# A change to a kernel

A Trainium2 kernel in raw Bass. Each change is traced through the code before it is run; then its result is given, and at the end why.

## The inputs

From the reference program:

~~~python
D_MODEL = 1024
BATCH = 1
SEQ = 512
DEPTH = 2
N_MIXERS = 2
N_SUBLAYERS = 3
ATTN_HEADS = 8
ATTN_HEAD_DIM = D_MODEL // (2 * ATTN_HEADS)
ATTN_V_DIM = 2 * ATTN_HEAD_DIM
Q_BLOCK = 128
NUM_BUCKETS = 32
MAX_DISTANCE = 128
HGRN_EXPAND = 128
HGRN_HEADS = D_MODEL // HGRN_EXPAND
HGRN_FORGET_DIM = HGRN_HEADS * HGRN_EXPAND
HGRN_HEAD_V = D_MODEL // HGRN_HEADS
HGRN_CHUNK = 64
D_FF = 2816
N_ATTN_LAYERS = (DEPTH + 1) // 2
N_HGRN_LAYERS = DEPTH // 2
EPS = 1e-6
DEPTH_2 = 1
GLA_HEADS = 4
GLA_DK = 48
GLA_DV = 96
GLA_GATE_RANK = 16
GLA_GATE_NORM = 16.0
GLA_CHUNK = 64
DSA_HEADS = 6
DSA_DH = 64
IDX_HEADS = 4
IDX_DIM = 32
TOPK_MAX = 256
QUERY_BLOCK = 128
POOL_GROUPS = 4
POOL_GC = 64
POOL_WINDOWS = (2, 4, 8, 16)
REL_BUCKETS = 32
REL_MAX_DIST = 128
GLA_W = GLA_HEADS * GLA_DV
DSA_W = DSA_HEADS * DSA_DH
POOL_W = POOL_GROUPS * POOL_GC
D_MIX = GLA_W + DSA_W + POOL_W
IN_COLS = sum(IN_SIZES)
_drawn_inputs = setup_inputs
def setup_inputs(seed=0):
    out = dict(first_inputs(seed))
    for name, value in second_inputs(seed + 1).items():
        if name != "x":
            out[name + "_2"] = value
    return out
def setup_inputs(seed=0):
    import zlib
    import numpy as np
    out = dict(_drawn_inputs(seed))
    spreads = {}
    factors = {'norm_g': 4.046,
     'attn_q_gain': 8.0,
     'attn_k_gain': 8.0,
     'attn_subln_gain': 8.0,
     'hgrn_out_gain': 25.08,
     'gla_gate_b_2': 18.137,
     'gla_norm_g_2': 22.685,
     'rel_bias_2': 64.0,
     'pool_scale_2': 18.654,
     'norm_g_2': 3.616,
     'gla_gate_w2_2': 3.954}
    for name, (base, spread) in spreads.items():
        noise = np.random.default_rng([zlib.crc32(name.encode()), seed]).standard_normal(out[name].shape)
        drawn = base * np.exp(spread * noise) if base else spread * noise
        out[name] = jnp.asarray(drawn.astype(out[name].dtype))
    for name, factor in factors.items():
        out[name] = (out[name] * factor).astype(out[name].dtype)
    return out
~~~

## The kernel

This version passes the check below. Parts that the changes do not touch are left out, as marked.

~~~python
from contextlib import ExitStack
import concourse.bass as bass
from concourse import mybir
P = 128
T = 512
D = 1024
KD = D // P
TT = T // P
FF = 2816
KF = FF // P
KH = KF // 2
SLOT = KH * P
# ... lines 13 to 66 left out
for _name, _n in (("F0", UP + DOWN), ("QKV", 24), ("WO", KD), ("F1", UP + DOWN), ("F2", UP + DOWN), ("HIN", 32),
                  ("HO", KD), ("F3", UP + DOWN), ("P2", len(SECOND)), ("OUT", KD)):
# ... lines 69 to 71 left out
def tiles_of(n):
    for f in ("F0", "F1", "F2", "F3"):
# ... lines 74 to 78 left out
        self.eng, self.own, self.count, self.last, self.i, self.per = eng, own, {}, None, None, {}
# ... lines 80 to 83 left out
        self.last = sem
# ... lines 85 to 106 left out
def program(nc, x, c, ada_w, ada_b, norm_g, ffn_w_in, ffn_w_down, attn_w_qkv, attn_w_o, attn_q_gain,
# ... lines 108 to 111 left out
    with ctx:
# ... lines 113 to 117 left out
        h_hi = sb("h_hi", [P, KD, T], F32R)
        h_lo = sb("h_lo", [P, KD, T], F32R)
        raw = sb("raw", [P, 4, SLOT])
        w_hi = sb("w_hi", [P, 2, SLOT], F32R)
# ... lines 122 to 218 left out
        B = [ctx.enter_context(nc.psum_tensor(f"bank{i}", [P, T], F32)) for i in range(8)]
# ... lines 220 to 224 left out
        hi_ready = sem("hi_ready")
        lo_ready = sem("lo_ready")
        used = sem("used")
# ... lines 228 to 365 left out
        FFN = (("F0", 0, 0, 2, 7), ("F1", 0, 1, 9, 9), ("F2", 1, 0, 0, 0), ("F3", 1, 1, 0, 0))
        def landings(n):
            total = 0
            for m in range(n % 4, n + 1, 4):
                if m >= FIRST["OUT"]:
                    total += 2
                elif m >= FIRST["P2"]:
# ... lines 373 to 384 left out
        def final_turn(pe, j):
# ... lines 386 to 388 left out
            for t in range(TT):
                s = slice(t * P, (t + 1) * P)
                bank = B[4] if j == KD - 1 and t % 2 else B[2 + j % 2]
                last = nc.tensor.transpose(bank[:, s], tmp[:, j % 2, s], ident[:, :])
# ... lines 393 to 459 left out
        def sibling(h, v, side):
            nb = T >> (v + 1)
            half = totals(h, v).rearrange("p (b two) -> p b two", two=2)[:, :, side:side + 1]
            return half.broadcast_to((P, nb, 1 << v))
# ... lines 464 to 483 left out
        NEXT = ("F0", "QKV", "F1", "F2", "HIN", "F3", "P2")
# ... lines 485 to 497 left out
        def w_place(n, a, b):
            if n in IN_H:
                x = 2 * IN_H[n]
                return tuple(half[:, x:x + 2, :].rearrange("p a n -> p (a n)")[:, a:b] for half in (h_hi, h_lo))
            return w_hi[:, n % 2, a:b], w_lo[:, n % 2, a:b]
        def weights_pe(pe, n, k, i=None):
            if n in HALVED and i is None:
                if k == 0:
                    pe.wait_ge(half_lo, HALVED[n] + 1)
                elif k == KD // 2:
                    pe.wait_ge(lo_ready, n + 1)
            elif k == 0:
                pe.wait_ge(lo_ready, plus(i, 4, n + 1))
        def split_hi(act, line, n, i=None):
            if n >= BLOCKS:
                return
            k = tiles_of(n)
            base = landings(n)
            if n in HALVED:
                act.wait_ge(used, n - 1)
                line(nc.scalar.activation(w_hi[:, n % 2, HALF:KD * P], raw[:, n % 4, HALF:KD * P], ACT.Copy), hi_ready)
                return
            act.wait_ge(landed[n % 4], plus(i, 16, base))
            if n in IN_H:
                act.wait_ge(used, FIRST["WO"])
            elif n - 2 in IN_H:
                act.wait_ge(used, n - 3)
            elif n >= 2:
                act.wait_ge(used, plus(i, 4, n - 1))
            if k == 9:
                line(nc.scalar.activation(w_hi[0:GV, n % 2, 0:GH * P], raw[0:GV, n % 4, 0:GH * P], ACT.Copy))
                line(nc.scalar.activation(w_hi[:, n % 2, GH * P:9 * P], raw[:, n % 4, GH * P:9 * P], ACT.Copy), hi_ready)
            else:
                line(nc.scalar.activation(w_place(n, 0, k * P)[0], raw[:, n % 4, 0:k * P], ACT.Copy), hi_ready)
        def split_lo(dve, line, n, i=None):
            if n >= BLOCKS:
                return
            k = tiles_of(n)
            dve.wait_ge(hi_ready, plus(i, 4, n + 1))
            if n in HALVED:
                line(nc.vector.tensor_tensor(w_lo[:, n % 2, HALF:KD * P], raw[:, n % 4, HALF:KD * P],
                                             w_hi[:, n % 2, HALF:KD * P].bitcast(F32), ALU.subtract), lo_ready)
                return
            if k == 9:
                line(nc.vector.tensor_tensor(w_lo[0:GV, n % 2, 0:GH * P], raw[0:GV, n % 4, 0:GH * P],
                                             w_hi[0:GV, n % 2, 0:GH * P].bitcast(F32), ALU.subtract))
                line(nc.vector.tensor_tensor(w_lo[:, n % 2, GH * P:9 * P], raw[:, n % 4, GH * P:9 * P],
                                             w_hi[:, n % 2, GH * P:9 * P].bitcast(F32), ALU.subtract), lo_ready)
            else:
                hi, lo = w_place(n, 0, k * P)
                line(nc.vector.tensor_tensor(lo, raw[:, n % 4, 0:k * P], hi.bitcast(F32), ALU.subtract), lo_ready)
        def back_bank(n, j):
            return B[j] if n in IN_H else B[j % 2]
        def residual_dve(dve, line, n, j, i=None):
            jj = plus(i, 2, j)
            dve.wait_ge(used, plus(i, 4, n + 1))
            bank = back_bank(n, j)
            xj = xT[:, bass.ds(jj, 1), :].rearrange("p a n -> p (a n)") if i is not None else xT[:, j, :]
            gc = gate_col[:, bass.ds(jj, 1)] if i is not None else gate_col[:, j:j + 1]
            line(nc.vector.scalar_tensor_tensor(out=xj, in0=bank[:, :], scalar=gc, in1=xj,
                                                op0=ALU.mult, op1=ALU.add), x_ready)
            if n >= FIRST["OUT"]:
                final_gain_dve(dve, line, j)
            if j == KD - 1:
                split_lo(dve, line, n + 2)
                line.settle()
                return
            dve.wait_ge(sq_ready, line.value(x_ready))
            line(nc.vector.tensor_tensor(sumsq[:, :], sumsq[:, :], sq[:, :], ALU.add), sum_ready)
        def residual_act(act, line, n, count, j, i=None):
            jj = plus(i, 2, j)
            if j == KD - 1:
                nc.scalar.preload_act_table_set("natural_log_exp_and_others")
                split_hi(act, line, n + 2)
            act.wait_ge(x_ready, plus(i, 2, count))
            xj = xT[:, bass.ds(jj, 1), :].rearrange("p a n -> p (a n)") if i is not None else xT[:, j, :]
            line(nc.scalar.activation(sq[:, :], xj, ACT.Square), sq_ready)
        def product(pe, n, out_ap, xs, i=None, waits=None, rows_of=None):
            last = None
            for k, (xh, xl) in enumerate(xs):
                weights_pe(pe, n, k, i)
                if waits:
                    pe.wait_ge(waits[0], waits[1] + k)
                r = rows_of[k] if rows_of else P
                wh, wl = (w[0:r] for w in w_place(n, k * P, (k + 1) * P))
                end = k == len(xs) - 1
                nc.tensor.matmul(out_ap, wh, xh, start=(k == 0), stop=False)
                nc.tensor.matmul(out_ap, wh, xl, start=False, stop=False)
# ... lines 586 to 591 stand in the diff
            for k, (xh, xl) in enumerate(H_TILES):
                pe.wait_ge(hhi_ready, KD * m + k + 1)
                for b in range(2):
                    s = (n + b) % 2
                    nc.tensor.matmul(banks[b][:, :], w_hi[:, s, k * P:(k + 1) * P], xh, start=(k == 0), stop=False)
                    nc.tensor.matmul(banks[b][:, :], w_lo[:, s, k * P:(k + 1) * P], xh, start=False, stop=False)
                pe.wait_ge(h_ready, KD * m + k + 1)
                for b in range(2):
                    s = (n + b) % 2
                    last = nc.tensor.matmul(banks[b][:, :], w_hi[:, s, k * P:(k + 1) * P], xl, start=False,
                                            stop=(k == KD - 1))
                    if k == KD - 1:
                        last.then_inc(used, 1)
                    elif k == KD // 2 - 1 and b == 0:
                        last.then_inc(half_used, 1)
        def product_part(pe, n, bank, part, waits=None):
            for k in range(4 * part, 4 * part + 4):
                weights_pe(pe, n, k)
                if waits:
                    pe.wait_ge(waits[0], waits[1] + k)
                xh, xl = H_TILES[k]
                wh, wl = w_hi[:, n % 2, k * P:(k + 1) * P], w_lo[:, n % 2, k * P:(k + 1) * P]
                nc.tensor.matmul(bank[:, :], wh, xh, start=(k == 0), stop=False)
                nc.tensor.matmul(bank[:, :], wh, xl, start=False, stop=False)
                last = nc.tensor.matmul(bank[:, :], wl, xh, start=False, stop=(k == KD - 1))
            if part == 1:
                last.then_inc(used, 1)
        def product_rows(pe, n, bank, width=P, waits=None):
            weights_pe(pe, n, 0)
            weights_pe(pe, n, KD // 2)
            last = None
            for t in range(TT):
                o = bank[:, t * width:(t + 1) * width]
                for k in range(KD):
                    xh, xl = h_hi[:, k, t * P:(t + 1) * P], h_lo[:, k, t * P:(t + 1) * P]
                    wh = w_hi[:, n % 2, k * P:k * P + width]
                    wl = w_lo[:, n % 2, k * P:k * P + width]
                    nc.tensor.matmul(o, xh, wh, start=(k == 0), stop=False)
                    nc.tensor.matmul(o, xl, wh, start=False, stop=False)
                    last = nc.tensor.matmul(o, xh, wl, start=False, stop=(k == KD - 1))
            last.then_inc(used, 1)
        def idle_turns(count):
            for _ in range(count):
                nc.tensor.matmul(B[7][:, 0:P], ones[:, :], ones[:, :], start=True, stop=True)
        def norm_pe(pe, m):
            pe.wait_ge(sum_ready, (KD - 1) * m)
            nc.tensor.matmul(B[5][:, :], ones[:, :], sumsq[:, :], start=True, stop=False)
            idle_turns(4)
            pe.wait_ge(sq_ready, KD * (m + 1))
            nc.tensor.matmul(B[5][:, :], ones[:, :], sq[:, :], start=False, stop=True).then_inc(rms_ps, 1)
            idle_turns(14)
        def first_norm_pe(pe):
            pe.wait_ge(diag_ready, TT)
            for t in range(TT):
                s = slice(t * P, (t + 1) * P)
                last = nc.tensor.matmul(B[5][:, s], ones[:, :], tmp[:, 2, s], start=True, stop=True)
            last.then_inc(rms_ps, 1)
        def norm_root_act(act, line, m):
            act.wait_ge(rms_ps, m + 1)
            line(nc.scalar.activation(lnt[:, :], B[5][:, :], ACT.Ln, bias=eps_c, scale=1.0 / D))
            line.settle()
            line(nc.scalar.activation(rstd[:, :], lnt[:, :], ACT.Exp, scale=-0.5), rstd_ready)
        def norm_act(act, line, m, after):
            if m:
                norm_root_act(act, line, m)
            for j in range(KD):
                act.wait_ge(t_ready, KD * m + j + 1)
                if m == 0:
                    act.wait_ge(shift_ready, 1)
                shift = mod[:, 24 * m + j:24 * m + j + 1] if m < 6 else small[:, 7:8]
                line(nc.scalar.activation(h_hi[:, j, :], tmp[:, j % 4, :], ACT.Identity, bias=shift), hhi_ready)
                if j == 5:
                    first_half_hi(act, line, m)
            if after:
                nc.scalar.preload_act_table(after)
        def norm_dve(dve, line, m):
            if m == 0:
                first_scale_dve(dve, line, 0)
                dve.wait_ge(shift_ready, 1)
            elif m < 6:
                line(nc.vector.tensor_scalar(scale_col[:, :], mod[:, 24 * m + 8:24 * m + 16], 1.0, None, ALU.add))
                line(nc.vector.tensor_scalar(gate_col[:, :], mod[:, 24 * m + 16:24 * m + 24],
                                             1.0 if m % 3 == 1 else 0.5, None, ALU.mult))
                line.settle()
                line(nc.vector.tensor_tensor(scale_col[:, :], scale_col[:, :], cols[:, 0, 8 * m:8 * m + 8], ALU.mult))
            else:
                line(nc.vector.tensor_copy(scale_col[:, :], cols[:, 0, 8 * m:8 * m + 8]))
                line(nc.vector.memset(gate_col[:, :], 1.0))
            if m:
                dve.wait_ge(rms_ps, m + 1)
                line(nc.vector.memset(sumsq[:, :], 0.0))
                line.settle()
            dve.wait_ge(rstd_ready, m + 1)
            def lower(j):
                dve.wait_ge(hhi_ready, KD * m + j + 1)
                shift = mod[:, 24 * m + j:24 * m + j + 1] if m < 6 else small[:, 7:8]
                line(nc.vector.scalar_tensor_tensor(out=h_lo[:, j, :], in0=tmp[:, j % 4, :], scalar=shift,
                                                    in1=h_hi[:, j, :].bitcast(F32), op0=ALU.add,
                                                    op1=ALU.subtract), h_ready)
            for j in range(KD):
                if j >= 4:
                    dve.wait_ge(h_ready, KD * m + j - 3)
                if m == 0 and j == SCALE_COLS[1][0]:
                    first_scale_dve(dve, line, 1)
                line(nc.vector.scalar_tensor_tensor(out=tmp[:, j % 4, :], in0=xT[:, j, :],
                                                    scalar=scale_col[:, j:j + 1], in1=rstd[:, :],
                                                    op0=ALU.mult, op1=ALU.mult), t_ready)
                if j:
                    lower(j - 1)
            lower(KD - 1)
            first_half_lo(dve, line, m)
        NORM_OF = {"F0": 0, "QKV": 1, "F1": 2, "F2": 3, "HIN": 4, "F3": 5, "P2": 6}
        RES_OF = {"F0": 1, "WO": 2, "F1": 3, "F2": 4, "HO": 5, "F3": 6, "OUT": 7}
        def ffn_pe(pe, name, fidx, q0, parts):
            n0 = FIRST[name]
            def up(n, i, m):
                for s in range(2):
                    pe.wait_ge(g_ready, plus(i, 2, 1 + KF * fidx + 2 * m + s))
                    if m == s == 0:
# ... lines 711 to 717 stand in the diff
            if parts:
                ada_quads_pe(pe, q0, parts)
            pe.wait_ge(g_ready, 1 + KF * (fidx + 1))
            xb = KD * RES_OF[name]
            with pe.Fori(0, KD // 2) as i:
                for s in range(2):
                    pe.wait_ge(x_ready, plus(i, 2, xb + s - 1))
                    bank = B[s][:, :]
                    for b in range(2):
                        n = n0 + UP + 2 * s + b
                        pe.wait_ge(lo_ready, plus(i, 4, n + 1))
                        for k in range(KH):
                            f = b * KH + k
                            if f == KF - 1 and s == 0:
                                pe.wait_ge(g_ready, 2 + KF * (fidx + 1))
                            wh, wl = w_hi[:, n % 2, k * P:(k + 1) * P], w_lo[:, n % 2, k * P:(k + 1) * P]
                            nc.tensor.matmul(bank, wh, g_hi[:, f, :], start=(f == 0), stop=False)
                            nc.tensor.matmul(bank, wh, g_lo[:, f, :], start=False, stop=False)
                            last = nc.tensor.matmul(bank, wl, g_hi[:, f, :], start=False, stop=(f == KF - 1))
                        last.then_inc(used, 1)
        SCALE_COLS = ((0, 2), (2, KD))
        def scale_bank(part):
            return B[6] if part else B[2]
        def first_scale_pe(pe):
            for part, (a, b) in enumerate(SCALE_COLS):
                if part == 0:
                    pe.wait_ge(first_summed, 1)
                else:
                    pe.wait_ge(ada_used, KD)
                for j in range(a, b):
                    last = nc.tensor.matmul(scale_bank(part)[:, j:j + 1], ada_sum[:, j * P:(j + 1) * P], ones[:, 0:1],
                                            start=True, stop=True)
                last.then_inc(first_scale, 1)
        def first_scale_dve(dve, line, part):
            a, b = SCALE_COLS[part]
            dve.wait_ge(first_scale, part + 1)
            line(nc.vector.tensor_tensor(mod[:, 8 + a:8 + b], scale_bank(part)[:, a:b], cols[:, 1, 8 + a:8 + b], ALU.add))
            line.settle()
            line(nc.vector.scalar_tensor_tensor(out=scale_col[:, a:b], in0=mod[:, 8 + a:8 + b], scalar=1.0,
                                                in1=cols[:, 0, a:b], op0=ALU.add, op1=ALU.mult))
            line.settle()
        quads = rows[:, 0, :]
        def ada_quads_pe(pe, q0, parts):
            pe.wait_ge(quads_ready, 1)
            pe.wait_ge(ada_summed, 2 * (q0 + parts - 2))
            nc.tensor.matmul(B[6][:, 0:32 * parts], quads, lnt[:, 0:32 * parts], start=True, stop=True)\
                .then_inc(ada_done, 1)
        def ada_turn_dve(dve, line, q, i=None):
            dve.wait_ge(ada_used, plus(i, 8, 8 * q))
            for half in range(2):
                line(nc.vector.transpose(tmp[:, 2 + half, :], ada_sum[:, half * T:(half + 1) * T]), ada_turned)
        def ada_sums(dve, line, q, slot, i=None):
            for half in range(2):
                dve.wait_ge(ada_turned, plus(i, 2, 2 * (q - 2) + half + 1))
                dst = lnt[:, bass.ds(plus(i, 32, 32 * slot + 16 * half), 16)]
                line(nc.vector.tensor_reduce(dst, tmp[:, 2 + half, :].rearrange("p (b n) -> p b n", n=32), AX_X, ALU.add),
                     ada_summed)
        def ada_quads_dve(dve, line, q0, parts):
            dve.wait_ge(ada_done, 2 if q0 == 2 else 3)
            a, b = 8 * q0, 8 * (q0 + parts)
            for d in range(4):
                r = slice(32 * d, 32 * d + 32)
                part = B[6][r, 0:32 * parts].rearrange("p (k d) -> p k d", d=4)[:, :, d:d + 1].rearrange("p k d -> p (k d)")
                m = min(b, P)
                line(nc.vector.tensor_tensor(mod[r, a:m], part[:, 0:m - a], cols[r, 1, a:m], ALU.add))
                if b > P:
                    line(nc.vector.tensor_tensor(mod[r, P:b], part[:, P - a:b - a], cols[r, 0, C_AB:C_AB + b - P], ALU.add))
            line.settle()
        NBIAS = HEADS + DH
        def bias_pe(pe):
            pe.wait_ge(tables_in, 16 * 4)
            nc.tensor.matmul(B[4][0:NBIAS, :], table[:, 640:640 + NBIAS], table[:, 0:T], start=True, stop=True)
            nc.tensor.matmul(B[7][0:NBIAS, 0:P], table[:, 640:640 + NBIAS], table[:, T:640],
                             start=True, stop=True).then_inc(bias_ps, 1)
        def bias_act(act, line):
            act.wait_ge(bias_ps, 1)
            line(nc.scalar.activation(bias_rows[:, 0:T], B[4][0:NBIAS, :], ACT.Copy), bias_sb)
            line(nc.scalar.activation(bias_rows[:, T:640], B[7][0:NBIAS, 0:P], ACT.Copy), bias_sb)
            act.wait_ge(bias_sb, 2)
            act.dma_start(bias_line.ap(), bias_rows[:, :]).then_inc(bias_lines_out, 16)
        def ada_first_pe(pe, kk):
            pe.wait_ge(first_landed[kk], 16)
            for half in range(2):
                last = nc.tensor.matmul(B[2 + half][0:1, :], cact[:, kk:kk + 1],
                                        first_tile(0, kk)[:, half * T:(half + 1) * T],
# ... lines 803 to 805 left out
        def ada_row_act(act, line):
            act.wait_ge(row_ps, 1)
            for half in range(2):
                line(nc.scalar.activation(tmp[0:1, half, :], B[2 + half][0:1, :], ACT.Copy), row_sb)
# ... lines 810 to 816 left out
        def ada_dve(dve, line, q, kk, i=None):
# ... lines 818 to 823 left out
            if kk == 0:
                if q == 2:
                    dve.wait_ge(first_scale, 2)
                elif q > 2 and q != 9:
                    dve.wait_ge(ada_turned, plus(i, 2, 2 * (q - 2)))
                line(nc.vector.tensor_scalar(ada_sum[:, :], tile, cact[:, 0:1], None, ALU.mult), ada_used)
            else:
                dve.wait_ge(ada_used, plus(i, 8, 8 * (q - 1) + kk))
                if q == 1 and kk == KD - 1:
                    for a, b in SCALE_COLS:
                        s = slice(a * P, b * P)
# ... lines 835 to 843 left out
        def ffn_act(act, line, name, fidx, parts):
            n0 = FIRST[name]
            def up(n, i, m):
                for s in range(2):
# ... lines 848 to 851 left out
                    act.wait_ge(used, plus(i, 4, n + 2 * s + 1))
# ... lines 853 to 870 left out
        def ffn_dve(dve, line, name, fidx, q0, parts):
            n0 = FIRST[name]
            def up(n, i, m, ada_end, ada_begin):
                for s in range(2):
# ... lines 875 to 888 left out
                    dve.wait_ge(used, plus(i, 4, n + 2 * s + 2))
# ... lines 890 to 920 left out
        def back_pe(pe, name, ybase, tiles, rows_of=None, pair=None, by_tile=False, skip=0):
            xb = KD * RES_OF[name]
            for j in range(skip, KD):
                if name == "WO" and j < 6:
                    pe.wait_ge(x_ready, xb + j - 3)
                elif j >= 2:
                    pe.wait_ge(x_ready, xb + j - 1)
                elif by_tile:
# ... lines 929 to 931 left out
                xs = [tuple(half[0:(rows_of[k] if rows_of else P)] for half in (pair or y_pair)(k)) for k in range(tiles)]
                product(pe, FIRST[name] + j, back_bank(FIRST[name] + j, j)[:, :], xs, waits=(y_ready, ybase) if by_tile and j == 0 else None,
                        rows_of=rows_of)
        def back_act(act, line, name):
            for j in range(KD):
# ... lines 937 to 939 left out
                elif j or name != "OUT":
# ... lines 941 to 946 left out
        def back_dve(dve, line, name):
            for j in range(KD):
# ... lines 949 to 951 left out
                elif j or name != "OUT":
# ... lines 953 to 1110 left out
        def head_rs_act(act, line, m, bank, ors):
# ... lines 1112 to 1114 left out
            line(nc.scalar.activation(ors, bank[:, :], ACT.Ln, bias=eps_c, scale=1.0 / P))
# ... lines 1116 to 1136 left out
        def passes(heads, blocks, steps_at):
            out, u = [], 0
            for g in range(heads + 1):
                for half in range(2 * blocks):
                    b = g * blocks + half // 2 if g < heads else None
                    st = None
                    if g and half in steps_at:
                        st, u = u, u + 1
                    out.append((b, half % 2, st))
            return out
        def attention_pe(pe):
# ... lines 1148 to 1153 left out
            def aux(b):
# ... lines 1155 to 1159 left out
                else:
                    for c_ in range(TT):
                        s = slice(c_ * P, (c_ + 1) * P)
# ... lines 1163 to 1166 left out
            step = rows_pe(pe, 0, HEADS, 2, lambda h, cc: aq[HD * cc:HD * cc + HD, h % 2, :],
                           lambda h, cc: ak[HD * cc:HD * cc + HD, h % 2, :],
                           lambda h, k: av[:, h % 2, k * P:(k + 1) * P], lambda h: slice(0, P), ready, ((5, sums),))
            for b, half, st in passes(HEADS, 3, STEP_AT):
                if b is not None:
                    if half == 0 and b >= 2:
                        pe.wait_ge(headsq, b - 1)
                    if b >= 2:
                        product_part(pe, n0 + b, B[b % 2], half)
                    elif b == half == 0:
                        product_pair(pe, 1, B)
                    if half == 0 and b:
# ... lines 1179 to 1193 left out
        def wo_part(pe, j, tiles):
            n = FIRST["WO"] + j
            for k in tiles:
                if k == 0:
# ... lines 1198 to 1200 left out
                    elif j == 2:
# ... lines 1202 to 1205 left out
                wh, wl = w_place(n, k * P, (k + 1) * P)
                nc.tensor.matmul(B[j][:, :], wh, y1_hi[:, k, :], start=(k == 0), stop=False)
                nc.tensor.matmul(B[j][:, :], wh, y1_lo[:, k, :], start=False, stop=False)
                last = nc.tensor.matmul(B[j][:, :], wl, y1_hi[:, k, :], start=False, stop=(k == KD - 1))
                if k == KD - 1:
                    last.then_inc(used, 1)
        def attention_act(act, line):
# ... lines 1213 to 1226 left out
            def copy(b):
                h = b // 3
                act.wait_ge(used, n0 + b + 1)
# ... lines 1230 to 1242 left out
            for b, half, st in passes(HEADS, 3, STEP_AT):
                if st is not None:
                    late(st, True)
                if b and half == 0:
# ... lines 1247 to 1255 left out
                if b is not None and half == 1:
# ... lines 1257 to 1269 left out
        def attention_dve(dve, line):
# ... lines 1271 to 1283 left out
            for b, half, st in passes(HEADS, 3, STEP_AT):
                if b and half == 0:
                    split_lo(dve, line, n0 + b + 1)
                    norm(b - 1)
                if b == 3 and half == 0:
# ... lines 1289 to 1302 left out
        def product_quarter(pe, n, bank, part, waits=None):
            for k in (2 * part, 2 * part + 1):
                weights_pe(pe, n, k)
                if waits:
                    pe.wait_ge(waits[0], waits[1] + k)
                xh, xl = H_TILES[k]
                wh, wl = w_hi[:, n % 2, k * P:(k + 1) * P], w_lo[:, n % 2, k * P:(k + 1) * P]
                nc.tensor.matmul(bank[:, :], wh, xh, start=(k == 0), stop=False)
                nc.tensor.matmul(bank[:, :], wh, xl, start=False, stop=False)
                last = nc.tensor.matmul(bank[:, :], wl, xh, start=False, stop=(k == KD - 1))
            if part == 3:
                last.then_inc(used, 1)
        def hgrn_pe(pe):
            n0 = FIRST["HIN"]
            nlev = LEVELS + 1
            def bank_free(b):
# ... lines 1319 to 1321 left out
                elif kind == "q":
                    pe.wait_ge(q_copied, j + 1)
                elif kind == "v":
# ... lines 1325 to 1327 left out
            def score(h, n):
                if n >= 2:
                    pe.wait_ge(lv_P, n - 1)
                for c_ in range(TT):
                    s = slice(c_ * P, (c_ + 1) * P)
# ... lines 1333 to 1335 left out
            def values(h):
# ... lines 1337 to 1339 left out
                for c_ in range(TT):
                    s = slice(c_ * P, (c_ + 1) * P)
# ... lines 1342 to 1348 left out
            def core(h, i):
# ... lines 1350 to 1352 left out
                elif i == 1:
# ... lines 1354 to 1357 left out
                elif i < 9:
# ... lines 1359 to 1365 left out
                elif i == 9:
                    pe.wait_ge(lv_L, LEVELS * (h + 1))
                    pe.wait_ge(vt_out, h + 1)
                    for c_ in range(TT - 1):
                        s = slice(c_ * P, (c_ + 1) * P)
                        last = nc.tensor.transpose(B[4][:, s], hL[:, h % 2, s], ident[:, :])
                    last.then_inc(st_T, 1)
                elif i == 10:
# ... lines 1374 to 1376 left out
                    for c_ in range(TT - 1):
                        s = slice(c_ * P, (c_ + 1) * P)
                        last = nc.tensor.matmul(B[5][:, s], hkn[:, s], hv[:, h % 2, c_, :], start=True, stop=True)
                    last.then_inc(st_U, 1)
                else:
# ... lines 1382 to 1386 left out
                    for c_ in range(TT):
                        s = slice(c_ * P, (c_ + 1) * P)
# ... lines 1389 to 1393 left out
            for s in range(4 * len(HORDER)):
# ... lines 1395 to 1399 left out
                elif b >= 2:
# ... lines 1401 to 1406 left out
        def hgrn_act(act, line):
            a = nc.scalar
            n0 = FIRST["HIN"]
            def gates(b, j):
                act.wait_ge(used, n0 + b + 1)
# ... lines 1412 to 1425 left out
            def query(b, j):
                act.wait_ge(used, n0 + b + 1)
# ... lines 1428 to 1430 left out
            def value(b, j):
                act.wait_ge(used, n0 + b + 1)
# ... lines 1433 to 1457 left out
            def gate(b, j):
                act.wait_ge(used, n0 + b + 1)
# ... lines 1460 to 1467 left out
            def epilogue(b):
# ... lines 1469 to 1471 left out
                elif kind == "q":
                    query(b, j)
                elif kind == "v":
# ... lines 1475 to 1477 left out
            for s in range(4 * len(HORDER)):
# ... lines 1479 to 1484 left out
                if part == 0:
# ... lines 1486 to 1492 left out
                    elif b:
# ... lines 1494 to 1514 left out
        def hgrn_dve(dve, line):
# ... lines 1516 to 1580 left out
            for s in range(4 * len(HORDER)):
# ... lines 1582 to 1586 left out
                if part == 2:
# ... lines 1588 to 1591 left out
                    elif kind == "v":
                        queries(j)
                    elif kind == "g" and j:
# ... lines 1595 to 1606 left out
                elif i is not None and 2 <= i < 9:
                    level(h, i - 2)
                elif i == 10:
# ... lines 1610 to 1641 left out
        def y_pair(k):
            if k < GH:
                return yg_hi[:, k, :], yg_lo[:, k, :]
            return (h_hi[:, k, :], h_lo[:, k, :]) if k < KD else (y8_hi[:, :], y8_lo[:, :])
# ... lines 1646 to 1653 left out
        def y_act(act, line, m):
            y_made(act, m)
            if m == GH:
                act.wait_ge(used, FIRST["OUT"])
# ... lines 1658 to 1664 left out
        def out_part(pe, j, ms):
# ... lines 1666 to 1672 left out
            for m in ms:
# ... lines 1674 to 1678 left out
                wh, wl = w_hi[0:r, n % 2, k * P:(k + 1) * P], w_lo[0:r, n % 2, k * P:(k + 1) * P]
                nc.tensor.matmul(B[j % 2][:, :], wh, hi[0:r], start=(m == 0), stop=False)
                nc.tensor.matmul(B[j % 2][:, :], wh, lo[0:r], start=False, stop=False)
                last = nc.tensor.matmul(B[j % 2][:, :], wl, hi[0:r], start=False, stop=(m == 8))
            if ms[-1] == 8:
                last.then_inc(used, 1)
# ... lines 1685 to 1688 left out
        def pool_diff(pool, line, t):
# ... lines 1690 to 1705 left out
            for r in range(2):
                s_w, w = sums[-2 + r]
                p = slice(64 * r, 64 * r + 64)
# ... lines 1709 to 1756 left out
        def second_pe(pe):
# ... lines 1758 to 1762 left out
            def value_turn(kind, t):
# ... lines 1764 to 1766 left out
                for c_ in range(TT):
                    s = slice(c_ * P, (c_ + 1) * P)
# ... lines 1769 to 1781 left out
            def scores(n):
# ... lines 1783 to 1788 left out
                r = slice(32 * h, 32 * h + 32)
# ... lines 1790 to 1799 left out
            def keys_turn(t):
                pe.wait_ge(gl_q, t + 1)
                turn_free("k%d" % t)
                for c_ in range(TT):
                    s = slice(c_ * P, (c_ + 1) * P)
                    last = t_.transpose(B[4][:, s], work[:, t, s], ident[:, :])
                last.then_inc(vt_ps, 1)
            def state_in(t):
# ... lines 1808 to 1813 left out
                for ch in range(7):
                    r0, bank = 64 * (ch % 2), B[5 + 2 * (ch % 2)]
                    for r in range(2):
                        h = 2 * t + r
                        last = t_.matmul(bank[64 * r:64 * r + 64, (ch // 2) * GV:(ch // 2 + 1) * GV],
# ... lines 1819 to 1821 left out
            def gla_scores(h):
                t, r = divmod(h, 2)
                rows_ = slice(64 * r, 64 * r + GK)
# ... lines 1825 to 1829 left out
                for c_ in range(TT):
                    s = slice(c_ * P, (c_ + 1) * P)
                    last = t_.matmul(B[2][:, s], z["gk"][rows_, t, s], z["gq"][rows_, t, s], start=True, stop=True)
                last.then_inc(gl_A, 1)
            def gla_out(h):
                t, r = divmod(h, 2)
                rows_ = slice(64 * r, 64 * r + GK)
# ... lines 1837 to 1840 left out
                for c_ in range(TT):
                    s = slice(c_ * P, (c_ + 1) * P)
# ... lines 1843 to 1863 left out
            step = rows_pe(pe, U2, DH, 1,
# ... lines 1865 to 1867 left out
                           lambda h: slice(64 * (h % 2), 64 * (h % 2) + 64), ready, ())
            for s in range(END):
# ... lines 1870 to 1872 left out
                elif 2 <= b < len(SECOND):
# ... lines 1874 to 1888 left out
                for t in range(2):
# ... lines 1890 to 1892 left out
                    elif at in (6, 9):
                        gla_scores(2 * t + (at == 9))
                    elif at == 7:
                        state_in(t)
                    elif at in (11, 14):
                        gla_out(2 * t + (at == 14))
                    elif at in (13, 16):
# ... lines 1900 to 1917 left out
        def second_act(act, line):
            s_ = nc.scalar
            n0 = FIRST["P2"]
            def evict(b):
                kind, t, _ = SECOND[b]
                act.wait_ge(used, n0 + b + 1)
# ... lines 1924 to 1962 left out
            def decays(t):
# ... lines 1964 to 1970 left out
                for ch in range(8):
                    s = slice(64 * ch, 64 * ch + 64)
# ... lines 1973 to 2012 left out
            for s in range(END):
# ... lines 2014 to 2027 left out
                for t in range(2):
# ... lines 2029 to 2031 left out
                    elif at == 6:
                        keys_out(t)
                    elif at in (7, 10):
                        gla_scores(2 * t + (at == 10))
                    elif at in (12, 15):
                        gla_out(2 * t + (at == 15))
                    elif at in (14, 17):
# ... lines 2039 to 2052 left out
        def second_dve(dve, line):
# ... lines 2054 to 2166 left out
            for s in range(END):
# ... lines 2168 to 2178 left out
                for t in range(2):
# ... lines 2180 to 2182 left out
                    elif at == 8:
                        states(t)
                    elif at in (15, 18):
# ... lines 2186 to 2189 left out
                if 0 <= r < TOPK // 8:
                    if not odd:
                        top_max(r)
                    elif r < TOPK // 8 - 1:
# ... lines 2194 to 2223 left out
        def _(sp):
# ... lines 2225 to 2292 left out
            for t in range(TT):
                scaled = fin_odd if t % 2 else fin_even
                for half, parts in ((0, 1), (1, 3)):
                    sp.wait_ge(scaled, 3 * (t // 2) + parts)
                    cs = slice(half * T, (half + 1) * T)
                    sp.dma_start(out[0, t * P:(t + 1) * P, cs], out_rows[:, t, cs]).then_inc(out_done[half], 16)
            for half in range(2):
                sp.wait_ge(out_done[half], 16 * TT)
        @block.gpsimd
        def _(pool):
# ... lines 2303 to 2328 left out
            for kk in range(KD):
                load_ada(pool, 2, kk, 0, slice(2 * D, 3 * D))
# ... lines 2331 to 2344 left out
            pool.wait_ge(used, FIRST["P2"])
            second_pool(pool, line)
        @block.scalar
        def _(act):
# ... lines 2349 to 2366 left out
            for t in range(TT):
                for half in range(2):
                    line(s.activation(ada[:, t, half * T:(half + 1) * T], x_rows[:, t, half * T:(half + 1) * T], ACT.Square,
                                      accum_out=small[:, 24 + 2 * t + half:25 + 2 * t + half]), sq_ready)
# ... lines 2371 to 2396 left out
            ffn_act(act, line, "F2", 2, 0)
# ... lines 2398 to 2402 left out
            ffn_act(act, line, "F3", 3, 0)
# ... lines 2404 to 2408 left out
        def _(dve):
# ... lines 2410 to 2472 left out
            ffn_dve(dve, line, "F2", 2, 0, 0)
# ... lines 2474 to 2477 left out
            ffn_dve(dve, line, "F3", 3, 0, 0)
# ... lines 2479 to 2483 left out
        def _(pe):
# ... lines 2485 to 2523 left out
            ffn_pe(pe, "F2", 2, 0, 0)
# ... lines 2525 to 2528 left out
            ffn_pe(pe, "F3", 3, 0, 0)
# ... lines 2530 to 2541 left out
def halving_masks():
# ... lines 2543 to 2545 left out
    for v in range(7):
        half = 1 << v
        m[:, v, :] = (s // (2 * half) == t // (2 * half)) & (s % (2 * half) < half) & (t % (2 * half) >= half)
# ... lines 2549 to 2578 left out
~~~

## The check

Each version is built for the chip and then run in the instruction-level simulator with its race detector on. The run must end, and the outputs must be finite and agree with the reference within bounds. A version can fail by a data race, a semaphore race, a deadlock, NaN or inf, wrong values, a read of memory that it has not written, or a refusal by the build. The simulator fills memory that was never written with NaN and refuses most reads of bytes that still belong to an earlier tile.

## Change 1, to the kernel above

~~~diff
--- before.py
+++ after.py
@@ -586,6 +586,26 @@
                 last = nc.tensor.matmul(out_ap, wl, xh, start=False, stop=end)
             last.then_inc(used, 1)
         H_TILES = [(h_hi[:, k, :], h_lo[:, k, :]) for k in range(KD)]
+        def product_halves(pe, n, bank, i):
+            weights_pe(pe, n, 0, i)
+            weights_pe(pe, n, KD // 2, i)
+            for half in range(2):
+                c = slice(half * T // 2, (half + 1) * T // 2)
+                for k in range(KD):
+                    wh, wl = w_place(n, k * P, (k + 1) * P)
+                    nc.tensor.matmul(bank[:, c], wh, h_hi[:, k, c], start=(k == 0), stop=False)
+                    nc.tensor.matmul(bank[:, c], wh, h_lo[:, k, c], start=False, stop=False)
+                    last = nc.tensor.matmul(bank[:, c], wl, h_hi[:, k, c], start=False, stop=(k == KD - 1))
+            last.then_inc(used, 1)
+        def product_by_rows(pe, n, bank, i):
+            weights_pe(pe, n, 0, i)
+            weights_pe(pe, n, KD // 2, i)
+            for k in range(KD):
+                wh, wl = w_place(n, k * P, (k + 1) * P)
+                nc.tensor.matmul(bank[:, :], wl, h_hi[:, k, :], start=(k == 0), stop=False)
+                nc.tensor.matmul(bank[:, :], wh, h_hi[:, k, :], start=False, stop=False)
+                last = nc.tensor.matmul(bank[:, :], wh, h_lo[:, k, :], start=False, stop=(k == KD - 1))
+            last.then_inc(used, 1)
         def product_pair(pe, m, banks):
             n = FIRST[NEXT[m]]
             pe.wait_ge(lo_ready, n + 2)
@@ -711,7 +731,12 @@
                         product_pair(pe, NORM_OF[name], B)
                         continue
                     for b in range(2):
-                        product(pe, n + 2 * s + b, B[2 * s + b][:, :], H_TILES, i)
+                        if name == "F2":
+                            product_halves(pe, n + 2 * s + b, B[2 * s + b], i)
+                        elif name == "F3":
+                            product_by_rows(pe, n + 2 * s + b, B[2 * s + b], i)
+                        else:
+                            product(pe, n + 2 * s + b, B[2 * s + b][:, :], H_TILES, i)
             up(n0, None, 0)
             with pe.Fori(0, KF // 2 - 1) as i:
                 up(n0 + 4, i, 1)
~~~

### Trace

1. Hunks, in order.
 - Hunk 1a adds `product_halves(pe, n, bank, i)`. It reads `w_hi`/`w_lo` through `w_place`, reads `h_hi`/`h_lo`, writes `bank[:, c]` for two column ranges, waits through `weights_pe`, and increments `used` once.
 - Hunk 1b adds `product_by_rows(pe, n, bank, i)`. It touches the same buffers over the full bank width, in the order wl·h_hi, wh·h_hi, wh·h_lo, and increments `used` once.
 - Hunk 2, in `up` of `ffn_pe`, sends "F2" to `product_halves` and "F3" to `product_by_rows`, with `B[2 * s + b]` passed as a tensor. Other names keep `product`.

2. Names and arguments. `name` is a parameter of `ffn_pe`, and `up` is nested in it, so the comparison is made while the program is generated. Both helpers are defined before `product_pair`, in the same scope. The old call passed `B[...][:, :]`; the new helpers receive the tensor and slice it themselves as `bank[:, c]` or `bank[:, :]`. The callers `ffn_pe(pe, "F2", 2, 0, 0)` and `ffn_pe(pe, "F3", 3, 0, 0)` reach the branches; F0 and F1 do not.

3. Columns of `product_halves`. With T = 512, `half * T // 2` gives 0 and 256, and `(half + 1) * T // 2` gives 256 and 512. So `c` is 0:256, then 256:512. The output is [128, 256] fp32, 1024 bytes, inside one 2 KiB bank. The moving operand `h_hi[:, k, c]` is [128, 256] with unit step, and the stationary one is [128, 128]. The dtypes are those of `product`: `h_hi`, `h_lo` and `w_hi` are declared F32R, and the `w_lo` that pairs with `h_hi` here also paired with it before.

4. Accumulation flags in `product_halves`. Does the second `start=True` destroy the first half? Half 0, k=0 clears the bits of the whole bank and overwrites columns 0:256, setting their bits. The remaining 23 matmuls of half 0 add there, and the one at k=7 has `stop=True`. Half 1, k=0 then issues `start=True` on 256:512. The Trainium skill's page on PSUM says that this clears the bits of the whole 2 KiB bank on the written quadrants, while the data stay.
 Nothing writes 0:256 again before the reader, so the lost bits have no matmul left to mislead. The two groups run one after the other and are never open together. Columns 256:512 get an overwrite and then 23 additions. Each half therefore holds the full sum over 8 tiles of three terms.

5. Flags in `product_by_rows`. At k=0 the first matmul is `wl` with `h_hi`, `start=True`; the next two have `start=False` and add. For k=1 to 7 the first has `start=(k == 0)`, which is False, so all three add. The stop stands on the last matmul of k=7. That makes 24 terms, the same set as in `product`, with only the fp32 addition order changed. No product is missing or doubled, and the rounding difference is of fp32 size.

6. Weight waits, outside the loop (m = 0). For s=0, `m == s == 0` takes `product_pair` and `continue`, so the new helpers first run at s=1 with n = n0+2 and n0+3, i=None. `weights_pe(pe, n, 0, None)` waits either `half_lo` or, when n is not in `HALVED`, `lo_ready >= n + 1`. `weights_pe(pe, n, KD // 2, None)` adds `lo_ready >= n + 1` for a halved n and nothing otherwise.
 In both cases `lo_ready >= n + 1` precedes every matmul of that product, which is needed because half 0 already sweeps all eight k. The definition of `HALVED` is left out, but either branch closes this.

7. Weight waits, inside `Fori`. `up(n0 + 4, i, 1)` calls with i set. `weights_pe(…, 0, i)` waits `plus(i, 4, n + 1)` on `lo_ready`. The call with k=4 falls to `elif k == 0` and emits nothing. On trip 0, s=0, b=0, n = n0+4 and the wait is n0+5. A middle trip, i=4, gives n0+21. The last, i=9 (the loop has KF // 2 - 1 = 10 trips), gives n0+41 for the first product and n0+44 for the fourth.
 This is one wait before each product, as the old k=0 wait was. `split_lo` increments `lo_ready` after writing `w_lo`, having waited `hi_ready`, so both planes are in place. This matters for `product_by_rows`, whose very first matmul reads `wl`; it is after the wait.

8. Slot parity. `w_place(n, ...)` returns `w_hi[:, n % 2, a:b]` unless n is in `IN_H`. The loop advances n by 4, so parity is constant over trips, and n0+4+2s+b alternates slots with b. `product` already used the same `w_place` call with the same n, and the split side calls the same function or, for a halved n, indexes `w_hi[:, n % 2, ...]` and `w_lo[:, n % 2, ...]` itself, so both sides choose the same place.

9. Could a weight slot be overwritten while half 1 still reads it? ScalarE's `split_hi` waits `used >= plus(i, 4, n - 1)` before rewriting the slot of block n-2, and `used` reaches that only through the increment of block n-2. In `product_halves` that increment is on `last`, which after both loops is the `wl` matmul of half 1, k=7. The skill's tensor engine page says that matmuls start and complete in program order, so every earlier read of the slot is done. In `product_by_rows` `last` is the third matmul of k=7, again the final instruction. The raw slot is not read by PE, so its release is untouched.

10. Counting `used`. Per s there are two products and two increments, and four per trip of `up`, matching the step 4 in `act.wait_ge(used, plus(i, 4, n + 2 * s + 1))` and the DVE wait with `+ 2`. Neither helper increments inside its loops; the `.then_inc` of `product_halves` stands after the `half` loop, so it fires once rather than twice. `half_used` was raised only in `product_pair`, which remains.

11. Is `h` complete at the first read? The old `product` got no `waits` here either, so the cover must come from earlier on the queue. `product_pair` waits `h_ready >= KD * m + k + 1` up to k=7 before its last matmuls, which means all eight `h_lo` tiles are written, and each `h_lo` write itself followed its `hhi_ready`. The helpers run behind those waits on the same PE queue, so sweeping all k for half 0 at once reads nothing unwritten.

12. Bank reuse. Before each s, `pe.wait_ge(g_ready, plus(i, 2, 1 + KF * fidx + 2 * m + s))` stands outside the b loop and was not touched. It precedes the first write to banks 2s and 2s+1 in either form. ScalarE waits the first `used` of the pair, reading bank 2s while PE writes bank 2s+1, a different bank. Could a reader touch bank 2s between half 0 and half 1? Only the single increment after half 1 lets it start, so no overlap arises. The lines left out in `ffn_act` keep their unchanged counts.

13. Progress. The new waits are the same thresholds as before, except that a halved n with i=None would wait for its second half earlier. `split_lo` and `split_hi` for that n wait only on landed data, `hi_ready` and `used >= n - 1`, satisfied by blocks before n, never by a partial result of n itself. No cycle is formed.

14. Weighing. No fault was found. The riskiest new access is the second `start=True` on a bank whose first half holds finished sums; it is closed by `for half in range(2)` standing outside the k loop, with bits cleared but data kept. Second is the early `wl` read in `product_by_rows`, closed by the `lo_ready` wait in `weights_pe`. The forecast is that the version will pass, with results differing by rounding only in F3.

Verdict before the run: it passes the check (chance of passing: 96 in 100).

### Result

The version passed the check. It also gave the right result on a Trainium2 chip.

## Why change 1 passed

A near version failed with a data race:

~~~text
RaceCondition: Single-core race (core 0)
WRITE(w_hi) without proper synchronization with prior op READ(w_hi) which is PE instruction #4414, but this WRITE is only synchronized with PE instructions through #4399.
Prior Instruction I-9798 :  PE Matmult out=[dt.float32@bank2_set:[[512, 128], [1, 256]]] in=[dt.float32r@h_lo_set+2048:[[4096, 128], [1, 256]], dt.float32r@w_hi_set+512:[[2816, 128], [1, 128]]] start_tensor_calc=False stop_tensor_calc=False tile_size=(128, 128) tile_position=(0, 0) 
[cut]
~~~

From that version to this one:

~~~diff
--- before.py
+++ after.py
@@ -589,4 +589,5 @@
         def product_halves(pe, n, bank, i):
             weights_pe(pe, n, 0, i)
+            weights_pe(pe, n, KD // 2, i)
             for half in range(2):
                 c = slice(half * T // 2, (half + 1) * T // 2)
@@ -599,4 +600,5 @@
         def product_by_rows(pe, n, bank, i):
             weights_pe(pe, n, 0, i)
+            weights_pe(pe, n, KD // 2, i)
             for k in range(KD):
                 wh, wl = w_place(n, k * P, (k + 1) * P)
~~~

In `product_halves` and `product_by_rows` the danger is a halved block outside the loop, where `i` is None. `weights_pe(pe, n, 0, i)` then waits only on `half_lo`. ScalarE refills the upper part later, with `w_hi[:, n % 2, HALF:KD * P]`, and VectorE follows with `w_lo` and `lo_ready`. The added `weights_pe(pe, n, KD // 2, i)` waits `lo_ready >= n + 1` before any matmul, so both splits are finished. `product` got this wait by calling `weights_pe` at every k.

The near version lacked the line. Its message names a PE read into `bank2` with 256 columns and `w_hi_set+512`: `product_halves`, F2, s=1, b=0. The steps in the message count elements (4096 and 2816 are the row lengths of `h_lo` and `w_hi` in elements), so the offsets 512 = 4 * 128 and 2048 = 4 * 512 give k=4, the first tile of the upper part. The write was ordered only through PE instruction #4399, while the read is #4414. The message does not print the writer, but the numbers fit the `HALF:` split of the same block, which waits only `used >= n - 1`. That count is reached by the last matmul of `product_pair` for b=0. If it is #4399, b=1 ends at #4400, the helper begins at #4401, and its fourteenth matmul, `wh` with `h_lo` at k=4, is #4414. The value of `HALF` is not printed; the wait at k = `KD // 2` fits a part that begins at tile 4, and then the reads of tiles 4 to 7 are unguarded.

The rule comes from the code: read the upper part only after `lo_ready`. For F3 the same gap is closed by the same line; its failure is not run. The version shown passed in the simulator and on the chip.

The trace in hindsight. Step 6 decided it: `lo_ready >= n + 1` "precedes every matmul of that product", whether or not the block is in `HALVED`, whose definition is left out. One step is slightly false: step 13 says that both splits "wait only on landed data, `hi_ready` and `used >= n - 1`", but the printed `HALVED` branch of `split_hi` waits only on `used` and returns before the landed wait. The conclusion there holds. Steps 7 and 10 recount correctly: ten trips, waits n0+5, n0+21, n0+41 and n0+44, four increments per trip. Step 12 leans on left-out lines of `ffn_act` for the bank readers. The pass settles that doubt, and the chip run supports the cleared bits of step 4 doing no harm.

To carry over. When a product helper replaces one that calls its weight wait at every k, check that it keeps the wait for weights made ready in a second part, here the one at k = `KD // 2`, before the first read of that part.
